# A change to a kernel

A Trainium2 kernel in raw Bass. Each change is traced through the code before it is run; then its result is given, and at the end why.

## The inputs

From the reference program:

~~~python
D_MODEL = 1024
BATCH = 1
SEQ = 512
DEPTH = 2
DEC_BATCH = 8
DEC_SEQ = 1
PAST_LEN = 4096
PAGE_SIZE = 128
D_MIX = D_MODEL
POOL_WIDTH = D_MIX // 4
POOL_WINDOWS = (2, 4, 8, 16)
POOL_GROUPS = len(POOL_WINDOWS)
POOL_GROUP_DIM = POOL_WIDTH // POOL_GROUPS
POOL_STATE = max(POOL_WINDOWS) - 1
MLSTM_WIDTH = D_MIX // 2
MLSTM_HEADS = 4
MLSTM_HEAD_DIM = MLSTM_WIDTH // MLSTM_HEADS
MLSTM_CHUNK = 128
GMLP_WIDTH = D_MIX // 4
GMLP_GROUPS = 4
GMLP_GROUP_DIM = GMLP_WIDTH // GMLP_GROUPS
GMLP_CHUNK = 128
D_IN = POOL_WIDTH + 4 * MLSTM_WIDTH + 2 * MLSTM_HEADS + 2 * GMLP_WIDTH
D_FF = 2816
N_EXPERTS = 8
TOP_K = 2
D_FF_EXPERT = 1408
PLE_DIM = 256
N_DENSE = (DEPTH + 1) // 2
N_MOE = DEPTH // 2
RMS_EPS = 1e-6
kernel_name = "hybrid_pool_mlstm_gmlp_decoder_step"
~~~

The reference program's inputs, by name, type and shape:

~~~text
x_prompt: float32 [1, 512, 1024]
x_sample: float32 [8, 1, 1024]
state_pool: float32 [2, 8, 15, 256]
state_mlstm_C: float32 [2, 8, 4, 128, 128]
state_mlstm_n: float32 [2, 8, 4, 128]
state_mlstm_m: float32 [2, 8, 4]
p_prompt: float32 [2, 1, 512, 256]
p_sample: float32 [2, 8, 1, 256]
norm_mix_pre: float32 [2, 1024]
norm_mix_post: float32 [2, 1024]
norm_ffn_pre: float32 [2, 1024]
norm_ffn_post: float32 [2, 1024]
norm_ple: float32 [2, 1024]
w_in: float32 [2, 1024, 2824]
pool_w: float32 [2, 4, 64, 64]
pool_scale: float32 [2, 256]
mlstm_b_i: float32 [2, 4]
mlstm_b_f: float32 [2, 4]
mlstm_norm_w: float32 [2, 512]
gmlp_norm_w: float32 [2, 256]
gmlp_ws: float32 [2, 4, 128, 128]
gmlp_bs: float32 [2, 4, 128]
w_out: float32 [2, 1024, 1024]
ffn_w_gate: float32 [1, 1024, 2816]
ffn_w_up: float32 [1, 1024, 2816]
ffn_w_down: float32 [1, 2816, 1024]
moe_router_w: float32 [1, 1024, 8]
moe_router_b: float32 [1, 8]
moe_w_gate: float32 [1, 8, 1024, 1408]
moe_w_up: float32 [1, 8, 1024, 1408]
moe_w_down: float32 [1, 8, 1408, 1024]
ple_w_gate: float32 [2, 1024, 1024]
ple_w_proj: float32 [2, 256, 1024]
~~~

## The kernel

This version passes the check below. Parts that the changes do not touch are left out, as marked.

~~~python
import concourse.bass as bass
from concourse import mybir
from contextlib import ExitStack
f32 = mybir.dt.float32
f32r = mybir.dt.float32r
u32 = mybir.dt.uint32
ACT = mybir.ActivationFunctionType
ALU = mybir.AluOpType
AXX = mybir.AxisListType.X
P = 128
DEPTH, DM, SEQ, NB = 2, 1024, 512, 8
TOK = SEQ + NB
HALF = TOK // 2
DC = DM // P
TT = SEQ // P
H, DH = 4, 128
NE, FS = 8, 1408
FCH = FS // P
# ... lines 19 to 24 left out
D_IN = 2824
GATE_COL = 2304
# ... lines 27 to 32 stand in the diff
def wout_base(L):
    return win_base(L) + WIN_P
def ffn_base(L):
    return wout_base(L) + WOUT_P
def ple_base(L):
    return ffn_base(L) + SLICES[L] * (GU_P + DOWN_P)
# ... lines 39 to 46 stand in the diff
        def sb(name, shape, dt=f32):
            return ctx.enter_context(nc.sbuf_tensor(name, shape, dt))
# ... lines 49 to 54 stand in the diff
        sq = z[:, 8:12]
        ht = z[:, 12:14]
        rn = z[:, 14]
        sg = z[:, 15]
        gt = z[:, 16]
# ... lines 60 to 71 stand in the diff
        y_hi = sb("y_hi", [P, DC, TOK], f32r)
        y_lo = sb("y_lo", [P, DC, TOK], f32r)
        rb = sb("region_b", [P, 2 * (FCH - DC) * TOK])
        EXT = PST + SEQ
        with nc.sbuf_tensor("p_hi", [P, 2, TOK], f32r) as p_hi, \
                nc.sbuf_tensor("p_lo", [P, 2, TOK], f32r) as p_lo:
            pass
        rc = sb("region_c", [P, 2, 2, EXT])
# ... lines 80 to 89 stand in the diff
        bdw = sb("bdw", [P, 2, P])
        gate_b = sb("gate_b", [H, 2, DEPTH])
        sg_b = sb("sg_b", [P, 2, DEPTH, 2])
        bsr = sb("bsr", [4, DEPTH, P])
# ... lines 94 to 99 stand in the diff
        rbias = sb("rbias", [P, NE])
        lg = sb("lg", [P, 5, NE])
        top = sb("top", [P, 5, 8])
# ... lines 103 to 108 stand in the diff
        grow = sb("grow", [NE, TOK])
        def view(region, at, *shape):
# ... lines 111 to 151 left out
        ident = const[:, C_ID:C_ID + P]
        blk = const[:, C_BLK:C_BLK + P]
        tri = const[:, C_TRI:C_TRI + P]
        one = const[:, C_ONE:C_ONE + 1]
        def bcol(c):
            return const[:, c:c + 1].to_broadcast([P, P])
        def pick(k, n, m=P):
# ... lines 159 to 164 stand in the diff
        hi_done, lo_done = sem("hi_done"), sem("lo_done")
        pe_slab = sem("pe_slab")
        pair_free = [sem("pair_free0"), sem("pair_free1")]
        x_in, c_in, w_small = sem("x_in"), sem("c_in"), sem("w_small")
        setup_pool = sem("setup_pool")
# ... lines 170 to 172 left out
        r_ready = sem("r_ready")
        ht_ready, h_hi_ok, h_ready = sem("ht_ready"), sem("h_hi_ok"), sem("h_ready")
# ... lines 175 to 192 left out
        kv_t, kv_ev, gb_ready, e_ready, e_mask, s_ready, w_ready, w_used = (
            sem(s) for s in ("kv_t", "kv_ev", "gb_ready", "e_ready", "e_mask", "s_ready", "w_ready", "w_used"))
        nd_ready, nd_ev, nd_max, kw_ready, c_ready, c_ev, c_out = (
            sem(s) for s in ("nd_ready", "nd_ev", "nd_max", "kw_ready", "c_ready", "c_ev", "c_out"))
        hq, hm, hd2, ha, hr, hy, hy2 = (sem(s) for s in ("hq", "hm", "hd2", "ha", "hr", "hy", "hy2"))
        sig_o, y_hi_ok, y_ok = sem("sig_o"), sem("y_hi_ok"), sem("y_ok")
# ... lines 199 to 204 stand in the diff
        y_st = [sem("y_st0"), sem("y_st1")]
        ctx.enter_context(nc.allow_non_contiguous_dma(reason="per-head rows and state columns are a few words each"))
# ... lines 207 to 215 stand in the diff
            for t in range(TT):
                sp.dma_start(x_tok[:, t, :], tokp[:, t, :]).then_inc(x_in, 16)
# ... lines 218 to 251 left out
                        def expert(w):
                            return A[w][0][bass.ds(e, 1)].rearrange("a (k p) n -> p (a k) n", p=P)
# ... lines 254 to 273 left out
        def _(pool):
# ... lines 275 to 287 left out
            for L in range(DEPTH):
                small.append((m0[:, L, :], A["state_mlstm_m"][L].rearrange("b h -> h b")))
                for g in range(4):
                    at = slice(64 * (g % 2), 64 * (g % 2) + 64)
                    small.append((sg_b[at, 0, L, g // 2:g // 2 + 1], A["gmlp_ws"][L, g, 0, 0:1].partition_broadcast(64)))
                    small.append((sg_b[at, 1, L, g // 2:g // 2 + 1], A["gmlp_bs"][L, g, 0:1].partition_broadcast(64)))
            for dst, src in small:
                pool.dma_start(dst, src).then_inc(w_small, 16)
                nsmall += 16
            pool.memset(gwf[:, :], 0.0)
            pool.memset(epsc[:, :], EPS)
            pool.memset(bdw[:, :, :], 0.0)
# ... lines 300 to 306 stand in the diff
                    pool.tensor_tensor(x[:, c], x[:, c], ut[:, c % 2], ALU.add).then_inc(x_upd, 1)
            for L in range(DEPTH):
# ... lines 309 to 405 left out
                for h in range(H):
                    hn = H * L + h
                    pool.wait_ge(hy, hn + 1)
                    pool.tensor_tensor(z[:, Z_O + h], num[:, h], z[:, Z_O + h], ALU.mult).then_inc(hy2, 1)
                pool.wait_ge(y_ok, L + 1)
                pool.dma_start(p_tok[:, 0:TT, :], A["p_prompt"][L, 0].rearrange("(t p) c -> p t c", p=P)).then_inc(p_in, 16)
# ... lines 412 to 418 stand in the diff
            pool.wait_ge(c_out, 16 * 2 * H * DEPTH)
            pool.wait_ge(C_st, 16 * NB * DEPTH)
        @block.tensor
        def _(pe):
            def mm(out, lhsT, rhs, start=True, stop=True):
                return nc.tensor.matmul(out, lhsT, rhs, start=start, stop=stop)
# ... lines 425 to 442 left out
            def slab(q, s, kc, rhs_hi, rhs_lo):
                pe.wait_ge(lo_done, q * 2 + (s + 1))
                if not (isinstance(q, int) and q == 0):
                    pe.wait_ge(pair_free[s], q)
                for k in range(kc):
                    whk, wlk = whi[:, s, k * P:(k + 1) * P], wlo[:, s, k * P:(k + 1) * P]
                    st, en = k == 0, k == kc - 1
                    for a in range(2):
                        o = lin[:, 2 * s + a, 0:HALF]
                        mm(o, whk, two(rhs_hi[:, k])[:, a], st, False)
                        mm(o, whk, two(rhs_lo[:, k])[:, a], False, False)
                    for a in range(2):
# ... lines 455 to 461 stand in the diff
                with pe.Fori(first, pairs) as i:
                    for s in range(2):
                        slab(i + base, s, kc[s], *rhs[s])
            hh, yy, gg, pp = (h_hi, h_lo), (y_hi, y_lo), (gu_hi, gu_lo), (p_hi, p_lo)
            for L in range(DEPTH):
# ... lines 467 to 591 left out
                for j in range(2):
                    if j == 1:
                        pe.wait_ge(p_ok, 2 * L + 1)
                    for t in range(TT):
                        nc.tensor.transpose(aux[:, 2, t * P:(t + 1) * P], p_tok[:, t, j * P:(j + 1) * P], ident)
# ... lines 597 to 629 stand in the diff
                stream(ple_base(L), PLE_P, kcs("ple"), (hh, pp))
            pe.wait_ge(pair_free[1], LAST_PAIR + 1)
            pe.wait_ge(ple_x, DC * DEPTH)
# ... lines 633 to 640 left out
        def _(act):
            def cp(out, in_, **k):
                return nc.scalar.activation(out, in_, ACT.Copy, **k)
            def split(q, s, kc):
                act.wait_ge(staged[s], q * 16 + 16)
# ... lines 646 to 659 stand in the diff
                    pair(i + base, i, kc[0])
                pair(base + pairs - 1, pairs - 1, after)
            act.wait_ge(setup_pool, 1)
            act.wait_ge(cols_t, 1)
            cp(cols[:, :], aux[:, 3, 0:96]).then_inc(cols_ok, 1)
# ... lines 665 to 671 left out
            def norm(N, src, ready):
                for c in range(DC):
                    if ready is not None:
                        act.wait_ge(ready[0], ready[1] + c + 1)
                    if N or c >= 4:
                        act.wait_ge(sq_used, N * DC + max(c - 3, 0))
                    nc.scalar.activation(sq[:, c % 4], src[:, c], ACT.Square).then_inc(sq_ready, 1)
                act.wait_ge(sq_used, (N + 1) * DC)
# ... lines 680 to 689 stand in the diff
                else:
                    nc.scalar.activation(out, in_, ACT.Ln)
                act.drain()
                return nc.scalar.activation(out, out, ACT.Exp, scale=-0.5)
            for L in range(DEPTH):
# ... lines 695 to 805 left out
                for j in range(2):
                    act.wait_ge(p_t, 2 * L + j + 1)
                    cp(p_hi[:, j, 0:SEQ], aux[:, 2, :])
                    cp(p_hi[:, j, SEQ:TOK], aux[:, 3, 0:NB]).then_inc(p_hi_ok, 1)
                act.wait_ge(pair_free[0], ffn_base(L))
# ... lines 811 to 845 stand in the diff
                norm(5 * L + 4, x, (x_upd, DC * (2 * L + 1)))
                round_h(3 * L + 2)
                def take_ple(s, q, i):
                    if s == 0:
                        act.wait_ge(pe_slab, q * 2 + 1)
# ... lines 851 to 857 stand in the diff
                if t >= 2:
                    act.wait_ge(y_st[t % 2], 16 * (t // 2))
                cp(y_tok[0:n, t % 2, :], lin[0:n, 0:2, :].rearrange("p a b -> p (a b)")).then_inc(yt_ev, 1)
        @block.vector
        def _(dve):
            def tt(out, a, b, op):
                return nc.vector.tensor_tensor(out, a, b, op)
            def stt(out, a, s, b, op0, op1):
                return nc.vector.scalar_tensor_tensor(out=out, in0=a, scalar=s, in1=b, op0=op0, op1=op1)
            def split(q, s, kc):
                dve.wait_ge(hi_done, q * 2 + (s + 1))
                tt(wlo[:, s, 0:kc * P], wst[:, s, 0:kc * P], whi[:, s, 0:kc * P].bitcast(f32), ALU.subtract).then_inc(lo_done, 1)
            def stream(base, pairs, kc, after, take):
                def pair(q, i, nxt):
                    split(q, 1, kc[1])
                    take(0, q, i)
                    if nxt:
                        split(q + 1, 0, nxt)
                    take(1, q, i)
                with dve.Fori(0, pairs - 1) as i:
                    pair(i + base, i, kc[0])
# ... lines 879 to 885 stand in the diff
                for c in range(DC):
# ... lines 887 to 892 stand in the diff
                    tt(h_lo[:, c], ht[:, c % 2], h_hi[:, c].bitcast(f32), ALU.subtract).then_inc(h_ready, 1)
            def normed(N, w):
                for c in range(DC):
# ... lines 896 to 901 stand in the diff
            for L in range(DEPTH):
                dve.wait_ge(gw_ok, L + 1)
                tt(gwl[:, :], gwf[:, :], gwh[:, :].bitcast(f32), ALU.subtract).then_inc(gw_lo, 1)
                dve.wait_ge(r_ready, 5 * L + 1)
# ... lines 906 to 913 left out
                for g, w in enumerate(WINDOWS):
                    lo, j = 64 * (g % 2), g // 2
# ... lines 916 to 981 left out
                for j in range(2):
                    dve.wait_ge(p_hi_ok, 2 * L + j + 1)
                    tt(p_lo[:, j, 0:SEQ], aux[:, 2, :], p_hi[:, j, 0:SEQ].bitcast(f32), ALU.subtract)
                    tt(p_lo[:, j, SEQ:TOK], aux[:, 3, 0:NB], p_hi[:, j, SEQ:TOK].bitcast(f32), ALU.subtract).then_inc(p_ok, 1)
# ... lines 986 to 1000 stand in the diff
                    dve.drain()
                    for t in range(5):
                        nc.vector.max_index(topi[:, t], top[:, t], lg[:, t])
# ... lines 1004 to 1043 stand in the diff
                make_h(3 * L + 2, 64 + 8 * L)
                def take_ple(s, q, i):
# ... lines 1046 to 1065 left out
def kernel(**inputs):
# ... lines 1067 to 1070 left out
    const = np.zeros((P, NCONST), np.float32)
    const[:, C_ID:C_ID + P] = np.eye(P)
    const[:64, C_BLK:C_BLK + 64] = 1 / 64
# ... lines 1074 to 1079 stand in the diff
        const[rows, C_RC + 16 * j:C_RC + 16 * j + 16] = 1 / np.minimum(w, np.arange(16) + 1)
# ... lines 1081 to 1091 left out
~~~

## The check

Each version is built for the chip and then run in the instruction-level simulator with its race detector on. The run must end, and the outputs must be finite and agree with the reference within bounds. A version can fail by a data race, a semaphore race, a deadlock, NaN or inf, wrong values, a read of memory that it has not written, or a refusal by the build. The simulator fills memory that was never written with NaN and refuses most reads of bytes that still belong to an earlier tile. The race detector takes semaphore waits and drains, with what follows from them, as order. Queue order serves between TensorE's matmuls and transposes, except in the row-tile case below; on another engine it does not order a compute instruction's write after an earlier compute instruction's read, whatever the distance. It also counts as data races, when nothing orders them, two engines on one PSUM bank and 32-partition quadrant, reads included; two matmuls from different row tiles of one tiling mode into one bank and quadrant; and two Pool instructions in which different Q7 cores both read or both write the same 16 partitions, the cores being counted from each operand's start partition. A wait on an engine's compute instruction covers its earlier compute instructions. Most reads of SBUF or PSUM bytes last written under another tensor's name are refused, padding included.

## Change 1, to the kernel above

~~~diff
--- before.py
+++ after.py
@@ -27,6 +27,10 @@
 GW = 36
 Z_POOL, Z_Q, Z_K, Z_V, Z_O, Z_GU, Z_GV = 0, 2, 6, 10, 14, 18, 20
 WIN_P, WOUT_P, GU_P, DOWN_P, PLE_P = 11, 4, 11, 4, 8
+CAP = 160
+CAP2 = CAP - P
+NMIN = 192
+NSLOT = NE * CAP
 SLICES = (2, NE)
 def win_base(L):
     return 0 if L == 0 else ple_base(0) + PLE_P
@@ -39,8 +43,8 @@
 LAST_PAIR = ple_base(DEPTH - 1) + PLE_P - 1
 MIX_PRE, MIX_POST, FFN_PRE, FFN_POST, PLE_PRE = range(5)
 R_F, R_IG, R_EM, R_G, R_M, R_A = range(6)
-C_ID, C_BLK, C_TRI, C_ONE, C_MEAN, C_MEANH, C_INVW, C_RC = 0, 128, 256, 384, 385, 386, 387, 389
-NCONST = C_RC + 2 * 16
+C_ID, C_BLK, C_TRI, C_ONE, C_MEAN, C_MEANH, C_INVW, C_RC, C_VAL = 0, 128, 256, 384, 385, 386, 387, 389, 421
+NCONST = C_VAL + 5
 def build(nc, A, O):
     ctx = ExitStack()
     with ctx:
@@ -49,6 +53,9 @@
         def sem(name):
             return ctx.enter_context(nc.semaphore(name))
         x = sb("x", [P, DC, TOK])
+        with nc.sbuf_tensor("z_before_xg", [P, 8 * TOK], f32), \
+                nc.sbuf_tensor("xg", [P, DC, 2, CAP], f32r) as xg:
+            pass
         zreg = sb("zreg", [P, 23 * TOK])
         z = zreg[:, :].rearrange("p (c t) -> p c t", t=TOK)
         acc = z[:, 0:8]
@@ -60,12 +67,19 @@
         ut = z[:, 17:19]
         p_tok = zreg[:, 19 * TOK:19 * TOK + 5 * PLE].rearrange("p (t c) -> p t c", c=PLE)
         gb = z[:, 22]
+        xs = zreg[:, 17 * TOK:17 * TOK + 2 * DM].rearrange("p (a c) -> p a c", c=DM)
         x_tok = zreg[:, 0:5 * DM].rearrange("p (t c) -> p t c", c=DM)
         y_tok = zreg[:, 0:2 * DM].rearrange("p (t c) -> p t c", c=DM)
         with nc.sbuf_tensor("h_hi", [P, DC, TOK], f32r) as h_hi, \
                 nc.sbuf_tensor("h_lo", [P, DC, TOK], f32r) as h_lo:
             pass
         ra = sb("region_a", [P, 2 * DC * TOK])
+        with nc.sbuf_tensor("gs", [P, FCH, 2, CAP], f32r) as gs:
+            pass
+        with nc.sbuf_tensor("htok", [P, 5, DM], f32) as htok:
+            pass
+        with nc.sbuf_tensor("yrow", [P, 2, 2, DM], f32) as yrow, nc.sbuf_tensor("ctok", [P, 2, DM], f32) as ctok:
+            pass
         with nc.sbuf_tensor("gu_hi", [P, FCH, TOK], f32r) as gu_hi, \
                 nc.sbuf_tensor("gu_lo", [P, FCH, TOK], f32r) as gu_lo:
             pass
@@ -80,10 +94,12 @@
         wst = sb("wst", [P, 2, KMAX * P])
         whi = sb("whi", [P, 2, KMAX * P], f32r)
         wlo = sb("wlo", [P, 2, KMAX * P], f32r)
+        with nc.sbuf_tensor("ys", [P, 2, DM], f32) as ys, nc.sbuf_tensor("ytb", [P, 2, CAP], f32) as ytb:
+            pass
         rows = sb("rows", [H, 6, TOK])
         const = sb("const", [P, NCONST])
         cols = sb("cols", [P, 96])
-        colrows = sb("colrows", [96, P])
+        colrows = ra[0:96, 0:P]
         gwf = sb("gwf", [P, DC * GW + 92])
         gwh = sb("gwh", [P, DC * GW + 92], f32r)
         gwl = sb("gwl", [P, DC * GW + 92], f32r)
@@ -94,6 +110,7 @@
         m0 = sb("m0", [H, DEPTH, NB])
         tsm = sb("tsm", [H, NB])
         epsc = sb("epsc", [P, 1])
+        spare = sb("spare", [P, 1])
         rwf = sb("rwf", [P, DC, NE])
         rwh = sb("rwh", [P, DC, NE], f32r)
         rwl = sb("rwl", [P, DC, NE], f32r)
@@ -103,6 +120,14 @@
         topi = sb("topi", [P, 5, 8], u32)
         topf = sb("topf", [P, 5, 8])
         gwt = sb("gwt", [P, 5, 2])
+        oh = sb("oh", [P, 2, 5, NE])
+        msk = sb("msk", [P, 5, NE])
+        rel = sb("rel", [P, 5, NE])
+        fits = sb("fits", [P, NE])
+        fitu = sb("fitu", [P, NE], u32)
+        idxf = sb("idxf", [P, 5, 2])
+        idxu = sb("idxu", [P, 5, 2], u32)
+        pick_e = sb("pick_e", [NE, P])
         gatet = sb("gatet", [P, 5, NE])
         gtmp = sb("gtmp", [P, 5, NE])
         iota8 = sb("iota8", [P, NE])
@@ -159,6 +184,8 @@
             return const[0:k, n:n + 1].to_broadcast([k, m])
         def two(ap):
             return ap.rearrange("p (a b) -> p a b", b=HALF)
+        xslot = nc.dram_tensor("xslot", ((NE + 1) * CAP, DM), f32).ap()
+        yslot = nc.dram_tensor("yslot", (NSLOT + 1, DM), f32).ap()
         lin = ctx.enter_context(nc.psum_tensor("lin", [P, 4, 512], f32))
         aux = ctx.enter_context(nc.psum_tensor("aux", [P, 4, 512], f32))
         staged = [sem("staged0"), sem("staged1")]
@@ -199,6 +226,13 @@
         p_in, p_t, p_hi_ok, p_ok = sem("p_in"), sem("p_t"), sem("p_hi_ok"), sem("p_ok")
         gt_ready, gu_hi_ok, gu_ok = sem("gt_ready"), sem("gu_hi_ok"), sem("gu_ok")
         acc0 = sem("acc0")
+        hx_t, hx_ok, x_zero, rt_oh, rt_cnt, rt_idx, xs_scat, xs_in, xg_t, xg_hi, xg_ok, pk = (
+            sem(s) for s in ("hx_t", "hx_ok", "x_zero", "rt_oh", "rt_cnt", "rt_idx", "xs_scat", "xs_in", "xg_t", "xg_hi",
+                             "xg_ok", "pk"))
+        silu_ok = sem("silu_ok")
+        yx_t, ys_ok, y_stored, cb_a, cb_b, cb_t, cb_acc = (
+            sem(s) for s in ("yx_t", "ys_ok", "y_stored", "cb_a", "cb_b", "cb_t", "cb_acc"))
+        y_back = [sem("y_back0"), sem("y_back1")]
         rw_ok, rw_lo, rt_lg, rt_max, rt_e, rt_gate, rt_t, rt_row, gb_mm, gb_ok = (
             sem(s) for s in ("rw_ok", "rw_lo", "rt_lg", "rt_max", "rt_e", "rt_gate", "rt_t", "rt_row", "gb_mm", "gb_ok"))
         yt_t, yt_ev, out_st = sem("yt_t"), sem("yt_ev"), sem("out_st")
@@ -207,9 +241,6 @@
         block = ctx.enter_context(nc.Block())
         def kcs(phase):
             return {"win": (8, 8), "wout": (8, 8), "gu": (8, 8), "down": (11, 11), "ple": (8, 2)}[phase]
-        def phases(L):
-            yield "win", win_base(L), WIN_P, 8
-            yield "wout", wout_base(L), WOUT_P, 8
         @block.sync
         def _(sp):
             tokp = A["x_prompt"][0].rearrange("(t p) c -> p t c", p=P)
@@ -300,7 +331,17 @@
             pool.iota(topi[:, 0, :], pattern=[[1, NE]], base=0, channel_multiplier=0)
             pool.drain()
             pool.tensor_copy(iota8[:, :], topi[:, 0, :]).then_inc(setup_pool, 1)
+            pool.memset(rb[:, 0:DM], 0.0)
+            pool.memset(lg[:, :, :], 0.0)
+            pool.drain()
+            xflat = xslot.rearrange("(p r) c -> p (r c)", r=12)
+            for n in range(12):
+                pool.dma_start(xflat[:, n * DM:(n + 1) * DM], rb[0:(NE + 1) * CAP // 12, 0:DM]).then_inc(x_zero, 16)
+            for n in range(2):
+                pool.dma_start(yslot[NSLOT:NSLOT + 1, n * 512:(n + 1) * 512], rb[0:1, 0:512]).then_inc(y_stored, 16)
             pool.wait_ge(w_small, nsmall)
+            pool.wait_ge(x_zero, 16 * 12)
+            pool.wait_ge(y_stored, 32)
             def add_x(N):
                 for c in range(DC):
                     pool.wait_ge(ut_ready, N * DC + c + 1)
@@ -412,7 +453,38 @@
                 pool.dma_start(p_tok[0:NB, TT, :], A["p_sample"][L, :, 0, :]).then_inc(p_in, 16)
                 add_x(2 * L)
                 pool.wait_ge(r_ready, 5 * L + 3)
+                if L:
+                    pool.memset(ytb[:, :, :], 0.0)
                 pool.memset(acc[:, :, :], 0.0).then_inc(acc0, 1)
+                if L:
+                    pool.wait_ge(hx_ok, DC)
+                    pool.wait_ge(rt_idx, 1)
+                    for t in range(5):
+                        n = P if t < TT else NB
+                        for k in range(2):
+                            pool.indirect_dma_start(out=xslot[:, :], out_offset=bass.IndirectOffsetOnAxis(ap=idxu[0:n, t, k:k + 1], axis=0),
+                                                    in_=htok[0:n, t, :], in_offset=None, bounds_check=NSLOT - 1,
+                                                    oob_is_err=False).then_inc(xs_scat, 16)
+                    pool.wait_ge(xs_scat, 16 * 10)
+                    def load_slots(at):
+                        pool.dma_start(xs[:, 0, :], xslot[bass.ds(at, P), :]).then_inc(xs_in, 16)
+                        pool.dma_start(xs[0:CAP2, 1, :], xslot[bass.ds(at + P, CAP2), :]).then_inc(xs_in, 16)
+                    load_slots(0)
+                    with pool.Fori(0, NE) as e:
+                        pool.wait_ge(xg_t, e * DC + DC)
+                        load_slots(e * CAP + CAP)
+                        pool.wait_ge(ys_ok, e * DC + DC)
+                        pool.dma_start(yslot[bass.ds(e * CAP, P), :], ys[:, 0, :]).then_inc(y_stored, 16)
+                        pool.dma_start(yslot[bass.ds(e * CAP + P, CAP2), :], ys[0:CAP2, 1, :]).then_inc(y_stored, 16)
+                    pool.wait_ge(y_stored, 32 * (NE + 1))
+                    for t in range(5):
+                        n = P if t < TT else NB
+                        if t >= 2:
+                            pool.wait_ge(cb_b, t - 1)
+                        for k in range(2):
+                            pool.indirect_dma_start(out=yrow[0:n, t % 2, k, :], out_offset=None, in_=yslot[:, :],
+                                                    in_offset=bass.IndirectOffsetOnAxis(ap=idxu[0:n, t, k:k + 1], axis=0),
+                                                    bounds_check=NSLOT, oob_is_err=False).then_inc(y_back[t % 2], 16)
                 add_x(2 * L + 1)
             pool.wait_ge(out_st, 16 * 5 * DEPTH)
             pool.wait_ge(m_out, 16 * 2 * DEPTH)
@@ -455,7 +527,7 @@
                         last = mm(lin[:, 2 * s + a, 0:HALF], wlk, two(rhs_hi[:, k])[:, a], False, en)
                 last.then_inc(pe_slab, 1)
             def stream(base, pairs, kc, rhs):
-                first = 1 if base == 0 else 0
+                first = 1 if isinstance(base, int) and base == 0 else 0
                 for q in range(first):
                     for s in range(2):
                         slab(0, s, kc[s], *rhs[s])
@@ -597,33 +669,119 @@
                     nc.tensor.transpose(aux[:, 3, 0:NB], p_tok[0:NB, TT, j * P:(j + 1) * P], ident[0:NB, 0:NB]).then_inc(p_t, 1)
                 norm(5 * L + 1)
                 norm(5 * L + 2)
+                if L:
+                    for c in range(DC):
+                        pe.wait_ge(ht_ready, DC * (3 * L + 1) + c + 1)
+                        if c >= 2:
+                            pe.wait_ge(hx_ok, c - 1)
+                        else:
+                            pe.wait_ge(r_ready, 5 * L + 3)
+                        for t in range(TT):
+                            nc.tensor.transpose(aux[:, 2 + c % 2, t * P:(t + 1) * P], ht[:, c % 2, t * P:(t + 1) * P], ident)
+                        nc.tensor.transpose(aux[0:NB, c % 2, 0:P], ht[:, c % 2, SEQ:TOK], ident).then_inc(hx_t, 1)
                 pe.wait_ge(h_ready, DC * (3 * L + 2))
                 if L:
                     pe.wait_ge(rw_lo, 1)
-                    for t in range(5):
-                        at = t * P if t < TT else TOK - P
+                    pe.wait_ge(hx_ok, DC)
+                    for t in range(TT):
+                        at = slice(t * P, (t + 1) * P)
                         for k in range(DC):
                             o = aux[:, 2, t * NE:(t + 1) * NE]
-                            mm(o, h_hi[:, k, at:at + P], rwh[:, k], k == 0, False)
-                            mm(o, h_lo[:, k, at:at + P], rwh[:, k], False, False)
-                            last = mm(o, h_hi[:, k, at:at + P], rwl[:, k], False, k == DC - 1)
+                            mm(o, h_hi[:, k, at], rwh[:, k], k == 0, False)
+                            mm(o, h_lo[:, k, at], rwh[:, k], False, False)
+                            mm(o, h_hi[:, k, at], rwl[:, k], False, k == DC - 1)
+                    for k in range(DC):
+                        o = aux[0:NB, 2, TT * NE:(TT + 1) * NE]
+                        mm(o, h_hi[:, k, SEQ:TOK].bitcast(f32), rwf[:, k], k == 0, False)
+                        last = mm(o, h_lo[:, k, SEQ:TOK].bitcast(f32), rwf[:, k], False, k == DC - 1)
                     last.then_inc(rt_lg, 1)
+                    pe.wait_ge(rt_oh, 1)
+                    for t in range(6):
+                        o = aux[:, 3, t * NE:(t + 1) * NE]
+                        for u in range(min(t, 5)):
+                            last = mm(o, bcol(C_ONE), msk[:, u], u == 0, t == 5 and u == 4)
+                        if t < 5:
+                            last = mm(o, tri, msk[:, t], t == 0, True)
+                    last.then_inc(rt_cnt, 1)
                     pe.wait_ge(rt_gate, 1)
                     for t in range(TT):
                         nc.tensor.transpose(aux[0:NE, 3, t * P:(t + 1) * P], gatet[:, t], ident)
                     nc.tensor.transpose(aux[0:NE, 2, 0:P], gatet[:, TT], ident).then_inc(rt_t, 1)
                     pe.wait_ge(rt_row, 1)
-                for e in range(SLICES[L]):
-                    if L:
-                        if e:
-                            pe.wait_ge(gb_ok, e)
+                    def slots_in(e, k, first=False):
+                        if k == 0:
+                            pe.wait_ge(xs_in, e * 32 + 32)
+                        if k >= 2:
+                            pe.wait_ge(xg_ok, e * DC + (k - 1))
+                        nc.tensor.transpose(aux[:, k % 2, 0:P], xs[:, 0, k * P:(k + 1) * P], ident)
+                        nc.tensor.transpose(aux[:, k % 2, P:CAP], xs[0:CAP2, 1, k * P:(k + 1) * P],
+                                            ident[0:CAP2, 0:CAP2]).then_inc(xg_t, 1)
+                    def rows_out(e, d):
+                        pe.wait_ge(pair_free[d % 2], e * (GU_P + DOWN_P) + (ffn_base(1) + GU_P + d // 2 + 1))
+                        if d >= 2:
+                            pe.wait_ge(ys_ok, e * DC + (d - 1))
+                        nc.tensor.transpose(aux[:, 2 + d % 2, 0:P], ytb[:, d % 2, 0:P], ident)
+                        nc.tensor.transpose(aux[0:CAP2, 2 + d % 2, P:2 * P], ytb[:, d % 2, P:CAP], ident).then_inc(yx_t, 1)
+                    def slab_slots(q, s, kc, rhs):
+                        pe.wait_ge(lo_done, q * 2 + (s + 1))
+                        pe.wait_ge(pair_free[s], q)
+                        for k in range(kc):
+                            whk, wlk = whi[:, s, k * P:(k + 1) * P], wlo[:, s, k * P:(k + 1) * P]
+                            hl = rhs[:, k].rearrange("p a t -> p (a t)")
+                            mm(lin[:, 2 * s, 0:2 * CAP], whk, hl, k == 0, False)
+                            last = mm(lin[:, 2 * s, 0:NMIN], wlk, hl[:, 0:NMIN], False, k == kc - 1)
+                        last.then_inc(pe_slab, 1)
+                    def expert(e, slots):
+                        b = e * (GU_P + DOWN_P) + ffn_base(1)
+                        with pe.Fori(0, GU_P) as i:
+                            for s in range(2):
+                                if slots:
+                                    slab_slots(i + b, s, DC, xg)
+                                else:
+                                    slab(i + b, s, DC, h_hi, h_lo)
+                        pe.wait_ge(gu_ok, e * GU_P + GU_P * (SLICES[0] + 1))
+                        for d in range(DC):
+                            q = b + (GU_P + d // 2)
+                            if slots:
+                                slab_slots(q, d % 2, FCH, gs)
+                            else:
+                                slab(q, d % 2, FCH, gu_hi, gu_lo)
+                            slots_in(e + 1, d)
+                            if d:
+                                rows_out(e, d - 1)
+                        rows_out(e, DC - 1)
+                    for k in range(DC):
+                        slots_in(0, k)
+                    with pe.Fori(0, NE) as e:
+                        fit = pe.value_load(fitu[0:1, bass.ds(e, 1)], min_val=0, max_val=1)
+                        pe.wait_ge(xg_ok, e * DC + DC)
+                        pe.wait_ge(pk, e + 1)
                         for a in range(2):
-                            last = mm(aux[:, 2 + a, 0:HALF], pick(NE, e), two(grow[:, :])[:, a])
+                            last = mm(aux[:, a, 0:HALF], pick_e[:, :], two(grow[:, :])[:, a])
                         last.then_inc(gb_mm, 1)
-                    b = ffn_base(L) + e * (GU_P + DOWN_P)
-                    stream(b, GU_P, kcs("gu"), (hh, hh))
-                    pe.wait_ge(gu_ok, GU_P * (SLICES[0] * L + e + 1))
-                    stream(b + GU_P, DOWN_P, kcs("down"), (gg, gg))
+                        pe.wait_ge(gb_ok, e + 1)
+                        with pe.If(fit == 1):
+                            expert(e, True)
+                        with pe.Else():
+                            expert(e, False)
+                    pe.wait_ge(pair_free[0], ple_base(1))
+                    pe.wait_ge(pair_free[1], ple_base(1))
+                    for t in range(5):
+                        n = P if t < TT else NB
+                        pe.wait_ge(cb_b, t + 1)
+                        if t >= 2:
+                            pe.wait_ge(cb_acc, t - 1)
+                        for c in range(DC):
+                            last = nc.tensor.transpose(lin[:, 2 * (t % 2) + c // 4, (c % 4) * P:(c % 4) * P + n],
+                                                       ctok[0:n, t % 2, c * P:(c + 1) * P], ident[0:n, 0:n])
+                        last.then_inc(cb_t, 1)
+                    pe.wait_ge(cb_acc, 5)
+                else:
+                    for e in range(SLICES[0]):
+                        b = ffn_base(0) + e * (GU_P + DOWN_P)
+                        stream(b, GU_P, kcs("gu"), (hh, hh))
+                        pe.wait_ge(gu_ok, GU_P * (e + 1))
+                        stream(b + GU_P, DOWN_P, kcs("down"), (gg, gg))
                 norm(5 * L + 3)
                 norm(5 * L + 4)
                 pe.wait_ge(h_ready, DC * (3 * L + 3))
@@ -646,14 +804,16 @@
                 if not (isinstance(q, int) and q == 0):
                     act.wait_ge(pe_slab, q * 2 + (s - 1))
                 cp(whi[:, s, 0:kc * P], wst[:, s, 0:kc * P]).then_inc(hi_done, 1)
-            def stream(base, pairs, kc, after, take):
+            def stream(base, pairs, kc, after, take, table=None):
+                if table is not None:
+                    nc.scalar.activation(spare[:, :], epsc[:, :], table)
                 def pair(q, i, nxt):
                     split(q, 1, kc[1])
                     take(0, q, i)
                     if nxt:
                         split(q + 1, 0, nxt)
                     take(1, q, i)
-                first = 1 if base == 0 else 0
+                first = 1 if isinstance(base, int) and base == 0 else 0
                 if first:
                     pair(0, 0, kc[0])
                 with act.Fori(first, pairs - 1) as i:
@@ -680,10 +840,14 @@
                 nc.scalar.activation(two(rn), aux[:, 0:2, 0:HALF], ACT.Ln, bias=epsc[:, :])
                 act.drain()
                 nc.scalar.activation(rn, rn, ACT.Exp, scale=-0.5).then_inc(r_ready, 1)
-            def round_h(N):
+            def round_h(N, rows_too=False):
                 for c in range(DC):
                     act.wait_ge(ht_ready, N * DC + c + 1)
                     cp(h_hi[:, c], ht[:, c % 2]).then_inc(h_hi_ok, 1)
+                    if rows_too:
+                        act.wait_ge(hx_t, c + 1)
+                        cp(htok[:, 0:TT, c * P:(c + 1) * P], aux[:, 2 + c % 2, :].rearrange("p (t d) -> p t d", d=P))
+                        cp(htok[0:NB, TT, c * P:(c + 1) * P], aux[0:NB, c % 2, 0:P]).then_inc(hx_ok, 1)
             def rsqrt(out, in_, eps=True):
                 if eps:
                     nc.scalar.activation(out, in_, ACT.Ln, bias=epsc[:, :])
@@ -811,35 +975,78 @@
                 act.wait_ge(pair_free[1], ffn_base(L))
                 norm(5 * L + 1, acc, None)
                 norm(5 * L + 2, x, (x_upd, DC * 2 * L))
-                round_h(3 * L + 1)
+                round_h(3 * L + 1, L == 1)
                 if L:
                     act.wait_ge(rt_max, 1)
                     nc.scalar.activation(gwt[:, :, 1], gwt[:, :, 1], ACT.Sigmoid).then_inc(rt_e, 1)
                     act.wait_ge(rt_t, 1)
                     cp(grow[:, 0:SEQ], aux[0:NE, 3, :])
                     act.drain()
-                    cp(grow[:, TOK - P:TOK], aux[0:NE, 2, 0:P]).then_inc(rt_row, 1)
-                for e in range(SLICES[L]):
-                    b = ffn_base(L) + e * (GU_P + DOWN_P)
-                    done = GU_P * (SLICES[0] * L + e)
-                    if L:
-                        act.wait_ge(gb_mm, e + 1)
-                        if e:
-                            act.wait_ge(gu_ok, done)
-                        cp(two(gb), aux[:, 2:4, 0:HALF]).then_inc(gb_ok, 1)
-                    def take_gu(s, q, i):
-                        if s == 0:
-                            act.wait_ge(pe_slab, q * 2 + 1)
-                            nc.scalar.activation(two(sg), lin[:, 0:2, 0:HALF], ACT.Silu).then_inc(pair_free[0], 1)
-                        else:
-                            if L:
-                                act.wait_ge(gt_ready, i + (GU_P * e + 1))
+                    cp(grow[:, SEQ:TOK], aux[0:NE, 2, 0:NB]).then_inc(rt_row, 1)
+                    def slots_hi(e, k):
+                        act.wait_ge(xg_t, e * DC + (k + 1))
+                        cp(xg[:, k, 0], aux[:, k % 2, 0:CAP]).then_inc(xg_hi, 1)
+                    def expert(e, slots):
+                        b = e * (GU_P + DOWN_P) + ffn_base(1)
+                        def take_gu(s, q, i):
+                            if s == 0:
+                                act.wait_ge(pe_slab, q * 2 + 1)
+                                if slots:
+                                    act.wait_ge(pair_free[0], q + 1)
+                                    ins = nc.scalar.activation(sg[:, 0:CAP], sg[:, 0:CAP], ACT.Silu)
+                                else:
+                                    ins = nc.scalar.activation(two(sg), lin[:, 0:2, 0:HALF], ACT.Silu)
+                                ins.then_inc(silu_ok, 1)
                             else:
                                 act.wait_ge(pair_free[1], q + 1)
-                            cp(gu_hi[:, bass.ds(i, 1)].rearrange("p a t -> p (a t)"), gt).then_inc(gu_hi_ok, 1)
-                    stream(b, GU_P, kcs("gu"), kcs("down")[0], take_gu)
-                    stream(b + GU_P, DOWN_P, kcs("down"), kcs("gu")[0] if e < SLICES[L] - 1 else kcs("ple")[0],
-                           lambda s, q, i: None)
+                                if slots:
+                                    ins = cp(gs[:, bass.ds(i, 1), 0].rearrange("p a t -> p (a t)"), gt[:, 0:CAP])
+                                else:
+                                    ins = cp(gu_hi[:, bass.ds(i, 1)].rearrange("p a t -> p (a t)"), gt)
+                                ins.then_inc(gu_hi_ok, 1)
+                        stream(b, GU_P, kcs("gu"), FCH, take_gu, ACT.Silu)
+                        for d in range(DC):
+                            q, s = b + (GU_P + d // 2), d % 2
+                            split(q + s, 1 - s, FCH if d < DC - 1 else DC)
+                            slots_hi(e + 1, d)
+                            if d:
+                                rows_b(e, d - 1)
+                        rows_b(e, DC - 1)
+                    def rows_b(e, d):
+                        if d == 0:
+                            act.wait_ge(y_stored, e * 32 + 32)
+                        act.wait_ge(yx_t, e * DC + (d + 1))
+                        cp(ys[:, :, d * P:(d + 1) * P],
+                           aux[:, 2 + d % 2, 0:2 * P].rearrange("p (a c) -> p a c", c=P)).then_inc(ys_ok, 1)
+                    for k in range(DC):
+                        slots_hi(0, k)
+                    with act.Fori(0, NE) as e:
+                        fit = act.value_load(fitu[0:1, bass.ds(e, 1)], min_val=0, max_val=1)
+                        act.wait_ge(gb_mm, e + 1)
+                        cp(two(gb), aux[:, 0:2, 0:HALF]).then_inc(gb_ok, 1)
+                        with act.If(fit == 1):
+                            expert(e, True)
+                        with act.Else():
+                            expert(e, False)
+                    for t in range(5):
+                        n = P if t < TT else NB
+                        act.wait_ge(y_back[t % 2], 32 * (t // 2 + 1))
+                        if t >= 2:
+                            act.wait_ge(cb_t, t - 1)
+                        cp(ctok[0:n, t % 2, :], yrow[0:n, t % 2, 0, :], scale=gwt[0:n, t, 0:1]).then_inc(cb_a, 1)
+                    act.wait_ge(cb_acc, 5)
+                else:
+                    for e in range(SLICES[0]):
+                        b = ffn_base(0) + e * (GU_P + DOWN_P)
+                        def take_gu0(s, q, i):
+                            if s == 0:
+                                act.wait_ge(pe_slab, q * 2 + 1)
+                                nc.scalar.activation(two(sg), lin[:, 0:2, 0:HALF], ACT.Silu).then_inc(pair_free[0], 1)
+                            else:
+                                act.wait_ge(pair_free[1], q + 1)
+                                cp(gu_hi[:, bass.ds(i, 1)].rearrange("p a t -> p (a t)"), gt).then_inc(gu_hi_ok, 1)
+                        stream(b, GU_P, kcs("gu"), kcs("down")[0], take_gu0, ACT.Silu)
+                        stream(b + GU_P, DOWN_P, kcs("down"), DC, lambda s, q, i: None)
                 act.wait_ge(pair_free[0], ple_base(L))
                 act.wait_ge(pair_free[1], ple_base(L))
                 norm(5 * L + 3, acc, None)
@@ -851,7 +1058,7 @@
                         if not (isinstance(i, int) and i == 0):
                             act.wait_ge(pair_free[1], q)
                         nc.scalar.activation(two(sg), lin[:, 0:2, 0:HALF], ACT.Sigmoid).then_inc(pair_free[0], 1)
-                stream(ple_base(L), PLE_P, kcs("ple"), kcs("win")[0] if L < DEPTH - 1 else 0, take_ple)
+                stream(ple_base(L), PLE_P, kcs("ple"), kcs("win")[0] if L < DEPTH - 1 else 0, take_ple, ACT.Sigmoid)
             for t in range(TT + 1):
                 n = P if t < TT else NB
                 act.wait_ge(yt_t, t + 1)
@@ -879,7 +1086,7 @@
                 pair(base + pairs - 1, pairs - 1, after)
             def nothing(s, q, i):
                 pass
-            def make_h(N, w):
+            def make_h(N, w, rows_too=False):
                 def scaled(c):
                     stt(ht[:, c % 2], x[:, c], cols[:, w + c:w + c + 1], rn, ALU.mult, ALU.mult).then_inc(ht_ready, 1)
                 scaled(0)
@@ -887,6 +1094,8 @@
                     if c + 1 < DC:
                         if c:
                             dve.wait_ge(h_ready, N * DC + c)
+                            if rows_too:
+                                dve.wait_ge(hx_t, c)
                         scaled(c + 1)
                     dve.wait_ge(h_hi_ok, N * DC + c + 1)
                     dve.wait_ge(ht_ready, N * DC + c + 1)
@@ -896,6 +1105,12 @@
                     if N or c >= 2:
                         dve.wait_ge(x_upd, N * DC + max(c - 1, 0))
                     stt(ut[:, c % 2], acc[:, c], cols[:, w + c:w + c + 1], rn, ALU.mult, ALU.mult).then_inc(ut_ready, 1)
+            def add_rows(t):
+                n = P if t < TT else NB
+                dve.wait_ge(cb_t, t + 1)
+                o = acc[:, :, t * P:t * P + n].rearrange("p (a c) t -> p a c t", a=2)
+                i = lin[:, 2 * (t % 2):2 * (t % 2) + 2, :].rearrange("p a (c t) -> p a c t", t=P)[:, :, :, 0:n]
+                tt(o, o, i, ALU.add).then_inc(cb_acc, 1)
             split(0, 0, DC)
             dve.wait_ge(cols_ok, 1)
             dve.wait_ge(x_ok, DC + 1)
@@ -986,15 +1201,17 @@
                 dve.wait_ge(r_ready, 5 * L + 2)
                 normed(2 * L, 16 + 8 * L)
                 dve.wait_ge(r_ready, 5 * L + 3)
-                make_h(3 * L + 1, 32 + 8 * L)
+                make_h(3 * L + 1, 32 + 8 * L, L == 1)
                 if L == 0:
                     nc.vector.tensor_copy(rwh[:, :, :], rwf[:, :, :])
                     dve.drain()
                     tt(rwl[:, :, :], rwf[:, :, :], rwh[:, :, :].bitcast(f32), ALU.subtract).then_inc(rw_lo, 1)
                 else:
                     dve.wait_ge(rt_lg, 1)
-                    tt(lg[:, :, :], aux[:, 2, 0:5 * NE].rearrange("p (t e) -> p t e", e=NE),
-                       rbias[:, :].rearrange("p (a e) -> p a e", a=1).to_broadcast([P, 5, NE]), ALU.add)
+                    rb8 = rbias[:, :].rearrange("p (a e) -> p a e", a=1)
+                    tt(lg[:, 0:TT, :], aux[:, 2, 0:TT * NE].rearrange("p (t e) -> p t e", e=NE),
+                       rb8.to_broadcast([P, TT, NE]), ALU.add)
+                    tt(lg[0:NB, TT, :], aux[0:NB, 2, TT * NE:(TT + 1) * NE], rbias[0:NB, :], ALU.add)
                     dve.drain()
                     for t in range(5):
                         nc.vector.max(top[:, t], lg[:, t])
@@ -1004,40 +1221,118 @@
                     tt(gwt[:, :, 1], top[:, :, 1], top[:, :, 0], ALU.subtract).then_inc(rt_max, 1)
                     dve.drain()
                     nc.vector.tensor_copy(topf[:, :, :], topi[:, :, :])
+                    dve.drain()
+                    for t in range(5):
+                        for k in range(2):
+                            nc.vector.tensor_scalar(oh[:, k, t], iota8[:, :], topf[:, t, k:k + 1],
+                                                    const[:, C_VAL + t:C_VAL + t + 1], ALU.is_equal, ALU.mult)
+                    dve.drain()
+                    tt(msk[:, :, :], oh[:, 0], oh[:, 1], ALU.add).then_inc(rt_oh, 1)
                     dve.wait_ge(rt_e, 1)
                     nc.vector.tensor_scalar(gwt[:, :, 0], gwt[:, :, 1], -1.0, 1.0, ALU.mult, ALU.add)
                     dve.drain()
                     for t in range(5):
-                        nc.vector.tensor_scalar(gtmp[:, t], iota8[:, :], topf[:, t, 0:1], gwt[:, t, 0:1], ALU.is_equal, ALU.mult)
-                        nc.vector.tensor_scalar(gatet[:, t], iota8[:, :], topf[:, t, 1:2], gwt[:, t, 1:2], ALU.is_equal, ALU.mult)
-                    dve.drain()
-                    tt(gatet[:, :, :], gatet[:, :, :], gtmp[:, :, :], ALU.add).then_inc(rt_gate, 1)
+                        nc.vector.tensor_scalar(gtmp[:, t], oh[:, 0, t], gwt[:, t, 0:1], None, ALU.mult)
+                        nc.vector.tensor_scalar(gatet[:, t], oh[:, 1, t], gwt[:, t, 1:2], None, ALU.mult)
+                    dve.drain()
+                    tt(gatet[:, :, :], gatet[:, :, :], gtmp[:, :, :], ALU.add)
+                    dve.wait_ge(rt_cnt, 1)
+                    nc.vector.tensor_scalar(fits[:, :], aux[:, 3, 5 * NE:6 * NE], float(CAP), None, ALU.is_le)
+                    nc.vector.tensor_scalar(rbias[:, :], iota8[:, :], float(CAP), float(-1 - NSLOT), ALU.mult, ALU.add)
+                    dve.drain()
+                    nc.vector.tensor_copy(fitu[:, :], fits[:, :])
+                    tt(rel[:, :, :], aux[:, 3, 0:5 * NE].rearrange("p (t e) -> p t e", e=NE),
+                       rb8.to_broadcast([P, 5, NE]), ALU.add)
+                    dve.drain()
+                    tt(rel[:, :, :], rel[:, :, :], fits[:, :].rearrange("p (a e) -> p a e", a=1).to_broadcast([P, 5, NE]), ALU.mult)
+                    dve.drain()
+                    for k in range(2):
+                        tt(oh[:, k], oh[:, k], rel[:, :, :], ALU.mult)
+                    dve.drain()
+                    for k in range(2):
+                        nc.vector.tensor_reduce(idxf[:, :, k], oh[:, k], AXX, ALU.add)
+                    dve.drain()
+                    nc.vector.tensor_scalar(idxf[:, :, :], idxf[:, :, :], float(NSLOT), None, ALU.add)
+                    dve.drain()
+                    nc.vector.tensor_copy(idxu[:, :, :], idxf[:, :, :]).then_inc(rt_idx, 1)
+                    dve.wait_ge(rt_idx, 1)
+                    nc.vector.tensor_copy(gtmp[:, :, :], gatet[:, :, :]).then_inc(rt_gate, 1)
                 dve.wait_ge(acc0, L + 1)
-                for e in range(SLICES[L]):
-                    b = ffn_base(L) + e * (GU_P + DOWN_P)
-                    done = GU_P * (SLICES[0] * L + e)
-                    if L:
+                if L:
+                    def slots_lo(e, k):
+                        dve.wait_ge(xg_hi, e * DC + (k + 1))
+                        tt(xg[:, k, 1], aux[:, k % 2, 0:CAP], xg[:, k, 0].bitcast(f32), ALU.subtract).then_inc(xg_ok, 1)
+                    def expert(e, slots):
+                        b = e * (GU_P + DOWN_P) + ffn_base(1)
+                        def take_gu(s, q, i):
+                            if s == 0:
+                                if slots:
+                                    dve.wait_ge(pe_slab, q * 2 + 1)
+                                    tt(sg[:, 0:CAP], lin[:, 0, 0:CAP], lin[:, 0, CAP:2 * CAP], ALU.add).then_inc(pair_free[0], 1)
+                                return
+                            dve.wait_ge(pe_slab, q * 2 + 2)
+                            if slots:
+                                tt(gt[:, CAP:2 * CAP], lin[:, 2, 0:CAP], lin[:, 2, CAP:2 * CAP], ALU.add)
+                                dve.drain()
+                            dve.wait_ge(silu_ok, e * GU_P + (i + 1))
+                            if slots:
+                                tt(gt[:, 0:CAP], sg[:, 0:CAP], gt[:, CAP:2 * CAP], ALU.mult).then_inc(pair_free[1], 1)
+                                src, hi, lo = gt[:, 0:CAP], gs[:, bass.ds(i, 1), 0], gs[:, bass.ds(i, 1), 1]
+                            else:
+                                tt(two(gt), two(sg), lin[:, 2:4, 0:HALF], ALU.mult).then_inc(pair_free[0], 1)
+                                dve.drain()
+                                tt(gt, gt, gb, ALU.mult).then_inc(pair_free[1], 1)
+                                src, hi, lo = gt, gu_hi[:, bass.ds(i, 1)], gu_lo[:, bass.ds(i, 1)]
+                            dve.wait_ge(gu_hi_ok, e * GU_P + (i + (GU_P * SLICES[0] + 1)))
+                            tt(lo.rearrange("p a t -> p (a t)"), src, hi.rearrange("p a t -> p (a t)").bitcast(f32),
+                               ALU.subtract).then_inc(gu_ok, 1)
+                        stream(b, GU_P, kcs("gu"), FCH, take_gu)
+                        for d in range(DC):
+                            q, s = b + (GU_P + d // 2), d % 2
+                            split(q + s, 1 - s, FCH if d < DC - 1 else DC)
+                            slots_lo(e + 1, d)
+                            dve.wait_ge(pe_slab, q * 2 + (s + 1))
+                            if slots:
+                                if d >= 2:
+                                    dve.wait_ge(yx_t, e * DC + (d - 1))
+                                tt(ytb[:, s], lin[:, 2 * s, 0:CAP], lin[:, 2 * s, CAP:2 * CAP], ALU.add).then_inc(pair_free[s], 1)
+                            else:
+                                tt(two(acc[:, d]), two(acc[:, d]), lin[:, 2 * s:2 * s + 2, 0:HALF], ALU.add).then_inc(pair_free[s], 1)
+                    for k in range(DC):
+                        slots_lo(0, k)
+                    with dve.Fori(0, NE) as e:
+                        fit = dve.value_load(fitu[0:1, bass.ds(e, 1)], min_val=0, max_val=1)
+                        nc.vector.tensor_copy(pick_e[:, :], ident[0:NE, bass.ds(e, 1)].to_broadcast([NE, P])).then_inc(pk, 1)
                         dve.wait_ge(gb_ok, e + 1)
-                    def take_gu(s, q, i):
-                        if s == 0:
-                            return
-                        dve.wait_ge(pe_slab, q * 2 + 2)
-                        dve.wait_ge(pair_free[0], q + 1)
-                        if L:
+                        with dve.If(fit == 1):
+                            expert(e, True)
+                        with dve.Else():
+                            expert(e, False)
+                    for t in range(5):
+                        n = P if t < TT else NB
+                        dve.wait_ge(cb_a, t + 1)
+                        stt(ctok[0:n, t % 2, :], yrow[0:n, t % 2, 1, :], gwt[0:n, t, 1:2], ctok[0:n, t % 2, :], ALU.mult, ALU.add).then_inc(cb_b, 1)
+                        if t:
+                            add_rows(t - 1)
+                    add_rows(4)
+                else:
+                    for e in range(SLICES[0]):
+                        b = ffn_base(0) + e * (GU_P + DOWN_P)
+                        def take_gu0(s, q, i):
+                            if s == 0:
+                                return
+                            dve.wait_ge(pe_slab, q * 2 + 2)
+                            dve.wait_ge(pair_free[0], q + 1)
                             tt(two(gt), two(sg), lin[:, 2:4, 0:HALF], ALU.mult).then_inc(pair_free[1], 1)
-                            dve.drain()
-                            tt(gt, gt, gb, ALU.mult).then_inc(gt_ready, 1)
-                        else:
-                            tt(two(gt), two(sg), lin[:, 2:4, 0:HALF], ALU.mult).then_inc(pair_free[1], 1)
-                        dve.wait_ge(gu_hi_ok, i + (done + 1))
-                        tt(gu_lo[:, bass.ds(i, 1)].rearrange("p a t -> p (a t)"), gt,
-                           gu_hi[:, bass.ds(i, 1)].rearrange("p a t -> p (a t)").bitcast(f32), ALU.subtract).then_inc(gu_ok, 1)
-                    def take_down(s, q, i):
-                        dve.wait_ge(pe_slab, q * 2 + (s + 1))
-                        o = acc[:, bass.ds(i * 2 + s, 1)].rearrange("p a (b c) -> p (a b) c", c=HALF)
-                        tt(o, o, lin[:, 2 * s:2 * s + 2, 0:HALF], ALU.add).then_inc(pair_free[s], 1)
-                    stream(b, GU_P, kcs("gu"), kcs("down")[0], take_gu)
-                    stream(b + GU_P, DOWN_P, kcs("down"), kcs("gu")[0] if e < SLICES[L] - 1 else kcs("ple")[0], take_down)
+                            dve.wait_ge(gu_hi_ok, i + (GU_P * e + 1))
+                            tt(gu_lo[:, bass.ds(i, 1)].rearrange("p a t -> p (a t)"), gt,
+                               gu_hi[:, bass.ds(i, 1)].rearrange("p a t -> p (a t)").bitcast(f32), ALU.subtract).then_inc(gu_ok, 1)
+                        def take_down0(s, q, i):
+                            dve.wait_ge(pe_slab, q * 2 + (s + 1))
+                            o = acc[:, bass.ds(i * 2 + s, 1)].rearrange("p a (b c) -> p (a b) c", c=HALF)
+                            tt(o, o, lin[:, 2 * s:2 * s + 2, 0:HALF], ALU.add).then_inc(pair_free[s], 1)
+                        stream(b, GU_P, kcs("gu"), kcs("down")[0], take_gu0)
+                        stream(b + GU_P, DOWN_P, kcs("down"), DC, take_down0)
                 dve.wait_ge(r_ready, 5 * L + 4)
                 normed(2 * L + 1, 48 + 8 * L)
                 dve.wait_ge(r_ready, 5 * L + 5)
@@ -1074,6 +1369,7 @@
     const[64:, C_BLK + 64:C_BLK + P] = 1 / 64
     const[:, C_TRI:C_TRI + P] = np.triu(np.ones((P, P)))
     const[:, C_ONE], const[:, C_MEAN], const[:, C_MEANH] = 1, 1 / DM, 1 / DH
+    const[:, C_VAL:C_VAL + TT], const[:NB, C_VAL + TT] = 1, 1
     for g, w in enumerate(WINDOWS):
         rows, j = slice(64 * (g % 2), 64 * (g % 2) + 64), g // 2
         const[rows, C_INVW + j] = 1 / w
~~~

### Trace

1. Hunks in order.
 - Constants: `CAP` 160, `CAP2` 32, `NMIN` 192, `NSLOT` 1280; `const` grows by 5 columns.
 - Overlays: `xg` over zreg words 4160 to 6720; `xs` over zreg 8840 to 10888; `gs`, `htok`, `yrow`/`ctok` over y_hi/y_lo; `ys`/`ytb` over rows; `colrows` becomes a view of region_a.
 - New small tiles `oh` to `pick_e`, and `spare`; DRAM `xslot` (1440 rows) and `yslot` (1281 rows); about 20 semaphores.
 - Pool: zeroes through `rb`, scatters, has a loop of 8 loads and stores, then gathers.
 - PE: token transposes, counts, slot slabs, `If`/`Else`, combine.
 - ACT and DVE: matching halves, with `stream` and `make_h` extended.

2. Zero fill. `r=12` gives 120 partitions; `rb[0:120, 0:1024]` fits in 3120 words. `pool.drain()` stands between the memset and the DMAs, and Pool waits `x_zero` 192 and `y_stored` 32. Whether another engine can write `rb` before then depends on left-out mixer lines.

3. Token rows. For c=0 PE waits `ht_ready` and `r_ready` 5L+3; for c=2 it waits `hx_ok` 1, for c=7 `hx_ok` 6. Banks 2+c%2 and c%2 are thus read by ACT before reuse. DVE writes ht again after `hx_t` c, which covers chunk c-1. ACT's second copy carries `hx_ok`. Neither race nor cycle shows.

4. Routing. Logits for the 8 samples go to `aux[0:NB, 2, 32:40]`; the rest of that `lg` tile holds the Pool memset, so no NaN enters. `tri` is upper triangular, so the matmul gives an inclusive rank. With `rbias = e*160 - 1 - 1280`, index = 160e + rank - 1 if the expert fits, else 1280. Invalid rows get 1280 through `C_VAL`. The overwrite of `rbias` comes after drains; `gtmp` and `oh` likewise. Scatter bound 1279 drops 1280; the gather reads the zeroed row 1280. The indices are distinct. The arithmetic holds.

5. Slot loads. Load 0 makes `xs_in` 32. At e=0 Pool waits `xg_t` 8 and loads rows 160 on; at e=7 it waits 64 and loads rows 1280 to 1439, which exist and are zero. PE's last `slots_in(8, 0)` wants 288, and nine loads give 288. `ys_ok` runs 8 to 64, `y_stored` 32 to 288. rows_b for e=0 wants 32, already met by the setup stores; for e=1 it wants 64. The counts close.

6. Banks in an expert. `slots_in` uses aux 0/1 and waits `xg_ok` from k=2; the gate matmul uses aux 0/1 after `xg_ok` 8e+8, and PE then waits `gb_ok`. `rows_out` uses aux 2/3 and waits `ys_ok`; at e=1, d=0 the earlier ACT reads are covered by `gb_ok`, which ACT issues after `rows_b(0, 7)`. The part of aux columns 128 to 255 that the 32-row transpose leaves was written by the token transposes. `xg` overlaps part of ht; `xg_t` follows PE's `h_ready` wait, which closes that.

7. Down-phase cycle? At d=3 ACT splits slab 4 once PE has finished slab 2; PE slab 3 needs `pair_free[1]` from d=1; PE `rows_out(e, 2)` needs DVE's d=2; ACT `rows_b(e, 2)` comes after `slots_hi(e+1, 3)`. Each wait looks backwards. At d=7 the split is of b+15, slab 0, with DC, which the next expert or the PLE phase takes up.

8. Operands of the new DVE instructions. The slot branch has
 `tt(sg[:, 0:CAP], lin[:, 0, 0:CAP], lin[:, 0, CAP:2 * CAP], ALU.add)`,
 `tt(gt[:, CAP:2 * CAP], lin[:, 2, 0:CAP], lin[:, 2, CAP:2 * CAP], ALU.add)` and
 `tt(ytb[:, s], lin[:, 2 * s, 0:CAP], lin[:, 2 * s, CAP:2 * CAP], ALU.add)`.
 `lin` comes from `nc.psum_tensor`, and `tt` is `nc.vector.tensor_tensor`. Both tensor inputs are therefore in PSUM. The PSUM page of the Trainium skill says that a VectorE instruction may take at most one tensor input from PSUM, and that a second one is read as zeros without an error. Neither input is a [P, 1] scalar, so the exemption for pointer scalars does not apply.

9. Does anything avoid that path? The instructions are emitted while tracing `expert(e, True)`, whatever `fit` is at run time. A builder check on operands would meet the first at `take_gu` of the first stream. The `Else` branch reads one PSUM operand with `sg` or `acc`, which is legal; `add_rows` also has one PSUM operand. If no builder check exists, the second half, the product with `xg[:, k, 1]` (for `ytb`, with `gs[:, k, 1]`), would be lost on the chip: a small residual term, so values would move only slightly. Whether the simulator models this is not stated.

10. Slot-branch order. DVE writes sg; ACT waits `pair_free[0]` q+1 and applies Silu in place; DVE waits `silu_ok` 11e+i+1, then multiplies. The next write of sg follows `gu_hi_ok`, which follows `pair_free[1]`. `gt` has a drain between its halves. Ordered. In `Else`, `pair_free[0]` rises after `silu_ok`, so bank 0/1 reads are done.

11. Combine. Gather t=2 waits `cb_b` 1; ACT t=2 waits `cb_t` 1; PE t=2 waits `cb_acc` 1; `y_back` targets are 32, 32, 64, 64, 96. DVE lags `add_rows` by one tile, and each wait looks backwards, so no cycle. yrow's bytes held `gs`, `gu_hi` or `htok`, whose last readers are behind `y_stored` 288.

12. Space. Large tiles in words: 4160 + 11960 + 8320 + 8320 + 3120 + 2108 + 8448 + 3120 = 49556, taking KMAX as 11. const 426, cols 96, gw tiles 1140, bdw and bsr 512, and grow 520 bring 52250. The small tiles add roughly 850: about 53100 words, 212400 bytes, under about 212,800. The margin is a few hundred bytes with some lines left out; `colrows` gives back 512 bytes per partition. The sum is tight, but gives no proof of overflow.

13. Weighing. Semaphores, banks and indices close in every traced place. Ten scatters in flight share one DRAM target, but at distinct rows, and Pool waits for all 160 counts. The one broken rule is the pair of PSUM inputs in step 8, three times, on every trace of the kernel. It would be met while building, before any schedule matters. The forecast is a refusal by the build; should the build admit it, the loss of the second operand or a pass remain possible.

Verdict before the run: the build refuses it (chance of passing: 27 in 100).

### Result

The version was refused by the build.

~~~text
AssertionError: tensor_tensor: in0 and in1 cannot both be in PSUM; an instruction reads at most one non-scalar input from PSUM (copy one to SBUF first)
  line 1085, in stream: pair(i + base, i, kc[0])
  line 1080, in pair: take(0, q, i)
  line 1271, in take_gu: tt(sg[:, 0:CAP], lin[:, 0, 0:CAP], lin[:, 0, CAP:2 * CAP], ALU.add).then_inc(pair_free[0], 1)
  line 1071, in tt: return nc.vector.tensor_tensor(out, a, b, op)
~~~

## Trying a fix

Step 8 found this fault. The refused in0 and in1 are the two halves of `lin[:, 0]` in the `sg` line, 1271, first met in `take_gu`. The `gt` and `ytb` lines repeat it; each needs one PSUM operand, so one reduction over both halves replaces each add.

~~~diff
--- before.py
+++ after.py
@@ -1269,9 +1269,9 @@
                                 if slots:
                                     dve.wait_ge(pe_slab, q * 2 + 1)
-                                    tt(sg[:, 0:CAP], lin[:, 0, 0:CAP], lin[:, 0, CAP:2 * CAP], ALU.add).then_inc(pair_free[0], 1)
+                                    nc.vector.tensor_reduce(sg[:, 0:CAP], lin[:, 0, 0:2 * CAP].rearrange("p (a t) -> p t a", a=2), AXX, ALU.add).then_inc(pair_free[0], 1)
                                 return
                             dve.wait_ge(pe_slab, q * 2 + 2)
                             if slots:
-                                tt(gt[:, CAP:2 * CAP], lin[:, 2, 0:CAP], lin[:, 2, CAP:2 * CAP], ALU.add)
+                                nc.vector.tensor_reduce(gt[:, CAP:2 * CAP], lin[:, 2, 0:2 * CAP].rearrange("p (a t) -> p t a", a=2), AXX, ALU.add)
                                 dve.drain()
                             dve.wait_ge(silu_ok, e * GU_P + (i + 1))
@@ -1296,5 +1296,5 @@
                                 if d >= 2:
                                     dve.wait_ge(yx_t, e * DC + (d - 1))
-                                tt(ytb[:, s], lin[:, 2 * s, 0:CAP], lin[:, 2 * s, CAP:2 * CAP], ALU.add).then_inc(pair_free[s], 1)
+                                nc.vector.tensor_reduce(ytb[:, s], lin[:, 2 * s, 0:2 * CAP].rearrange("p (a t) -> p t a", a=2), AXX, ALU.add).then_inc(pair_free[s], 1)
                             else:
                                 tt(two(acc[:, d]), two(acc[:, d]), lin[:, 2 * s:2 * s + 2, 0:HALF], ALU.add).then_inc(pair_free[s], 1)
~~~

Each reduction takes one PSUM tensor, seen as 160 pairs of a high and a low product, and writes the same 160 words as the add did. Semaphores, drains and space stay as they were, since no buffer or instruction is added. The new risk is small: the transposed view must suit `tensor_reduce`. The larger risk is a second fault in the untested routing, branches or overlays that the refusal hid. A pass is somewhat more likely than not. Chance of passing: 62 in 100.

The patched version passed the check.

The run confirms that the three reductions build and pass in the simulator; the patched version was not run on a chip. It tested them together, so none is proven alone. The patch cures the fault: each instruction reads one PSUM tensor and forms the same 160 sums, with no added wait. It gives up no part of the change. The printed lines show no fourth place to mend.

## Why change 1 failed

The deciding rule is that a VectorE instruction takes at most one non-scalar input from PSUM; the Trainium skill's PSUM page states it, and the builder checks it.

Before the change, the matmuls with `rhs_hi` and `rhs_lo` accumulated into the same columns of `lin`, so there were no halves to add. The printed VectorE instructions that read `lin` then took their other tensor from SBUF, such as `sg` or `acc`.

On a chip. The build refuses this version, so no program exists and nothing reaches a chip.

The trace in hindsight. Steps 8 and 9 decided it: the one-input rule, and the first refusal placed in `take_gu` of the first stream.

The refusal settles step 9's doubt whether the builder checks these operands: it does. The refused build ran nothing. The pass of the patched version then bears on what was left open: the check accepts the zero fill of step 2, the orderings of steps 3 to 7, 10 and 11, and that the tiles of step 12 fit, although the sum itself rested on an assumed `KMAX` of 11 and a rough 850 words of small tiles. No second fault showed. Both branches were built, but a run takes only one for each expert, and the message does not say whether each of them ran.

To carry over. When a change adds a VectorE instruction with two tensor inputs, such as a `tensor_tensor` that sums two halves of a matmul result, check that at most one of them is in PSUM ([P, 1] pointer scalars do not count), and check it in every traced branch, whichever one run time selects.
